# A change to a kernel

A Trainium2 kernel in raw Bass. Each change is traced through the code before it is run; then its result is given, and at the end why.

## The inputs

From the reference program:

~~~python
D_MODEL = 1024
BATCH = 1
SEQ = 2048
DEPTH = 1
HEAD_DIM = 64
ROPE_THETA = 10000.0
RMS_EPS = 1e-6
NEG_INF = -1e30
DIL_PAIRS = ((128, 1), (512, 4), (2048, 16))
DIL_HEADS = 4
DIL_TOTAL_HEADS = len(DIL_PAIRS) * DIL_HEADS
DIL_W = DIL_TOTAL_HEADS * HEAD_DIM
DIL_BLOCK = 64
SWA_Q_HEADS = 8
SWA_KV_HEADS = 2
SWA_WINDOW = 128
SWA_BLOCK = 128
SWA_QW = SWA_Q_HEADS * HEAD_DIM
SWA_KVW = SWA_KV_HEADS * HEAD_DIM
N_BRANCHES = 2
IN_SPLITS = tuple(int(v) for v in np.cumsum([DIL_W, DIL_W, DIL_W, SWA_QW, SWA_KVW, SWA_KVW, D_MODEL]))
IN_WIDTH = 3 * DIL_W + SWA_QW + 2 * SWA_KVW + N_BRANCHES * D_MODEL
MOE_GROUPS = 4
EXPERTS_PER_GROUP = 8
N_EXPERTS = MOE_GROUPS * EXPERTS_PER_GROUP
TOP_K = 2
D_EXPERT = 512
MOE_BLOCK = 128
N_MOD = 6
kernel_name = 'hybrid_dilated_swa_hmoe_adaln_encoder'
_drawn_inputs = setup_inputs
def setup_inputs(seed: int = 0) -> dict:
    key = jax.random.key(seed)
    ks = jax.random.split(key, 20)
    f32 = jnp.float32
    nrm = lambda k, shape, fan: jax.random.normal(k, shape, f32) * (fan ** -0.5)
    L, D = DEPTH, D_MODEL
    return {
        'x': jax.random.normal(ks[0], (BATCH, SEQ, D), f32),
        'c': jax.random.normal(ks[1], (BATCH, D), f32),
        'positions': jnp.broadcast_to(jnp.arange(SEQ, dtype=jnp.int32), (BATCH, SEQ)),
        'w_ada': nrm(ks[2], (L, D, N_MOD * D), D),
        'b_ada': 0.02 * jax.random.normal(ks[3], (L, N_MOD * D), f32),
        'g_mix': 1.0 + 0.05 * jax.random.normal(ks[4], (L, D), f32),
        'w_in': nrm(ks[5], (L, D, IN_WIDTH), D),
        'sink_logits': jax.random.normal(ks[6], (L, SWA_Q_HEADS), f32),
        'w_branch_a': nrm(ks[7], (L, DIL_HEADS * HEAD_DIM, D), DIL_HEADS * HEAD_DIM),
        'w_branch_b': nrm(ks[8], (L, SWA_QW, D), SWA_QW),
        'w_out': nrm(ks[9], (L, D, D), D),
        'g_ffn': 1.0 + 0.05 * jax.random.normal(ks[10], (L, D), f32),
        'w_group': nrm(ks[11], (L, D, MOE_GROUPS), D),
        'b_group': 0.01 * jax.random.normal(ks[12], (L, MOE_GROUPS), f32),
        'w_route': nrm(ks[13], (L, D, N_EXPERTS), D),
        'b_route': 0.01 * jax.random.normal(ks[14], (L, N_EXPERTS), f32),
        'w_expert_gate': nrm(ks[15], (L, N_EXPERTS, D, D_EXPERT), D),
        'w_expert_up': nrm(ks[16], (L, N_EXPERTS, D, D_EXPERT), D),
        'w_expert_down': nrm(ks[17], (L, N_EXPERTS, D_EXPERT, D), D_EXPERT),
        'g_final': 1.0 + 0.05 * jax.random.normal(ks[18], (D,), f32),
    }
def setup_inputs(seed=0):
    import zlib
    import numpy as np
    out = dict(_drawn_inputs(seed))
    spreads = {}
    factors = {'sink_logits': 8.0, 'b_group': 3.189, 'b_route': 3.824}
    for name, (base, spread) in spreads.items():
        noise = np.random.default_rng([zlib.crc32(name.encode()), seed]).standard_normal(out[name].shape)
        drawn = base * np.exp(spread * noise) if base else spread * noise
        out[name] = __import__('jax').numpy.asarray(drawn.astype(out[name].dtype))
    for name, factor in factors.items():
        out[name] = (out[name] * factor).astype(out[name].dtype)
    return out
~~~

## The kernel

This version passes the check below. Parts that the changes do not touch are left out, as marked.

~~~python
import numpy as np
import concourse.bass as bass
from concourse import mybir
from contextlib import ExitStack
F32 = mybir.dt.float32
F32R = mybir.dt.float32r
BF16 = mybir.dt.bfloat16
F16 = mybir.dt.float16
I32 = mybir.dt.int32
ALU = mybir.AluOpType
ACT = mybir.ActivationFunctionType
AX = mybir.AxisListType
ds = bass.ds
P = 128
SEQ = 2048
D = 1024
KD = D // P
TT = SEQ // P
HD = 64
HALF = HD // 2
# ... lines 21 to 23 left out
SCALE = HD ** -0.5
EPS = 1e-6
# ... lines 26 to 28 left out
E = 32
GROUPS = 4
PER_GROUP = E // GROUPS
DE = 512
KE = DE // P
BLK = 128
MAX_BLOCKS = SEQ * 2 // BLK + E
CHUNK = 512
PAD_ROWS = P
ROUND = 4
ROUNDS = SEQ // P // ROUND
FIRST_MOD = 4
LAG = ROUND + 1
# ... lines 42 to 50 stand in the diff
PASSES = 8
# ... lines 52 to 56 left out
STAT = HD + 2
OUT_K = 6
GATE_COLS = KD * 2 * P + OUT_K * P
CHUNKS = SEQ // CHUNK
TILES = CHUNK // P
NJOBS = 6
def wait(eng, sem, n):
    if not (isinstance(n, int) and n <= 0):
        eng.wait_ge(sem, n)
class Chain:
    def __init__(self, eng, sem):
        self.eng, self.sem, self.n = eng, sem, 0
# ... lines 69 to 74 left out
def two_pi_parts():
    rest, parts = 2 * np.pi, []
    for bits in (8, 10, 24):
        scale = 2.0 ** (bits - 1 - np.floor(np.log2(rest)))
# ... lines 79 to 84 left out
def body(nc, A, out, ctx):
# ... lines 86 to 94 left out
    class Plan:
        def __init__(self, at):
            self.at = at
        def __call__(self, name, shape, dt=F32):
            size = int(np.prod(shape[1:])) * {F32: 4, F32R: 4, I32: 4, BF16: 2, F16: 2}[dt]
            t = nc.alloc_sbuf_tensor_at("sb_" + name, shape, dt, offset=self.at)
            self.at += (size + 31) // 32 * 32
            return t
    base = nc.sbuf_base
# ... lines 104 to 110 stand in the diff
    hT = keep("hT", [P, KD, SEQ])
    after_hT = keep.at
# ... lines 113 to 116 left out
    cos_t = top("cos_t", [P, 3 * TT, HALF])
    sin_t = top("sin_t", [P, 3 * TT, HALF])
# ... lines 119 to 125 left out
    ang, turn = sin_t, cos_t
    m2 = Plan(after_hT)
# ... lines 128 to 133 stand in the diff
    kT_dil = m2("kT_dil", [P, SEQ + 2 * HD])
    v_dil = m2("v_dil", [P, TT + 1, P])
    kT_swa_at = m2.at
# ... lines 137 to 150 left out
    late_sum = [m2(f"late_sum{c}", [P, CHUNK]) for c in range(2)]
    late_row = m2("late_row", [1, CHUNK])
    assert m2.at <= top_start, (m2.at, top_start)
    in_swa = Plan(kT_swa_at + P * 4)
    late_bias = in_swa("late_bias", [1, CHUNK])
# ... lines 156 to 172 stand in the diff
    x_hi = [m4(f"x_hi{c}", [P, KD, CHUNK], F32R) for c in range(2)]
# ... lines 174 to 206 left out
    x_in = [m5(f"x_in{c}", [P, D]) for c in range(2)]
# ... lines 208 to 277 left out
    acc = m9("acc", [P, 2 * ROUND, D])
# ... lines 279 to 288 left out
    bank = [ctx.enter_context(nc.psum_tensor(f"bank{i}", [P, 512], F32)) for i in range(3)]
    S_ps = ctx.enter_context(nc.psum_tensor("S_ps", [P, 2, 512], F32))
    E_ps = ctx.enter_context(nc.psum_tensor("E_ps", [P, 2, 512], F32))
    O_ps = ctx.enter_context(nc.psum_tensor("O_ps", [P, 512], F32))
    PS = [bank[0], bank[1], bank[2], S_ps[:, 0, :], S_ps[:, 1, :], E_ps[:, 0, :], E_ps[:, 1, :], O_ps]
    sems = {}
    def sem(name):
        if name not in sems:
            sems[name] = ctx.enter_context(nc.semaphore(name))
        return sems[name]
# ... lines 299 to 301 left out
    block = ctx.enter_context(nc.Block())
# ... lines 303 to 324 left out
    def ring_count(e, j):
        first = 2 if j % RING >= 2 * RING - KD else 1
# ... lines 327 to 332 stand in the diff
        if isinstance(T, int) and T - after >= KD - 1 and (T - after) % KD == KD - 1 and (T - after) // KD < LATE_CHUNKS:
            return (T - after) // KD
        return None
# ... lines 336 to 359 left out
        for T in range(STEPS, STEPS + 3):
# ... lines 361 to 363 left out
    JOBS = ([(0, "b", k) for k in range(4)], [(u, "a", k) for k in range(2) for u in range(2)], [(1, "b", k) for k in range(4)],
# ... lines 365 to 367 left out
    JOB_STEP = 2
# ... lines 369 to 374 left out
    def _(sp):
        xv = A["x"].rearrange("a (t p) n -> p (a t) n", p=P)
        wq = A["w_qkv"].rearrange("n (k p) m -> p n k m", p=P)
# ... lines 378 to 389 stand in the diff
            sp.dma_start(late_w[m % 2][:].rearrange("p (a n) -> p a n", a=1), wv[:, k:k + 1, j * CHUNK:(j + 1) * CHUNK]).then_inc(sem(f"late_in{m % 2}"), 16)
        def late_offsets_in(i):
            wait(sp, sem("late_rows"), i)
            j = FIRST_MOD + i
            sp.dma_start(late_bias[:], A["b_ada"][0:1, j * CHUNK:(j + 1) * CHUNK]).then_inc(sem("g_in"), 16)
            if j // 2 == 4:
                sp.dma_start(late_gain[:], A["g_ffn"][0:1, (j % 2) * CHUNK:(j % 2 + 1) * CHUNK]).then_inc(sem("g_in"), 16)
        def late_out(i):
            sp.wait_ge(sem("late_rows"), i + 1)
            j = FIRST_MOD + i
            sp.dma_start(rows_d[j // 2:j // 2 + 1, (j % 2) * CHUNK:(j % 2 + 1) * CHUNK], late_row[:]).then_inc(sem("rows_out"), 16)
# ... lines 401 to 404 left out
            sp.dma_start(w_raw[c][:].rearrange("p (a b m) -> p a b m", a=1, b=1), wq[:, ds(n // TT, 1), ds(t // 2, 1), c * PIECE:(c + 1) * PIECE]).then_inc(sem(f"w_in{c}"), 16)
# ... lines 406 to 429 stand in the diff
            if late_piece(T) is not None and T + 1 < LATE:
                late_in(T + 1)
            if late_piece(T) is not None and T % KD == KD // 2:
# ... lines 433 to 435 left out
            if g is not None:
                S = T - 3
                s, t = (S // TT) % 2, tile_of(S)
                tok = first_token(g, t)
                for u in units(g):
                    sp.wait_ge(sem("o_done"), unit(g, S, u) + 1)
                    if g < 3:
                        d = dilation(g)
                        dst = o_dil[g:g + 1, ds(tok, P, step=d), ds(s * (2 * STAT), 2 * STAT)]
                        src = o_row[1 - c][u][:].rearrange("p h m -> p (h m)")
                        dst = dst.rearrange("a p m -> (a p) m")
                    else:
                        dst = o_swa[ds(tok, P), ds(s * 256 + u * 128, 128)].rearrange("p (h m) -> p h m", h=2)
                        src = o_row[1 - c][u][:, :, 0:HD]
# ... lines 450 to 534 left out
                sp.wait_ge(sem("gu_lo_ready"), k - RING + 1)
# ... lines 536 to 539 left out
                    sp.wait_ge(sem("gu_lo_ready"), KD * (e + 1) + j - RING + 1)
                elif isinstance(e, int) and e == 0:
                    sp.wait_ge(sem("gu_lo_ready"), KD - RING + j + 1)
                elif j < RING - KE:
                    sp.wait_ge(sem("gu_lo_ready"), KD * e + RING + j + 1)
                else:
                    sp.wait_ge(sem("dn_lo_ready"), KE * e - RING + j + 1)
# ... lines 547 to 554 left out
            sp.wait_ge(sem("dn_lo_ready"), KE * (E - 2) + k + 1)
            dn_piece(E - 1, k, (KD + k) % RING)
        sp.wait_ge(sem("dn_lo_ready"), KE * E)
        for t, row in ((gt2b, rows_d[5:6, :]), (gfb, A["g_final"].rearrange("(a n) -> a n", a=1))):
# ... lines 559 to 593 left out
    @block.gpsimd
# ... lines 595 to 601 stand in the diff
        for k in range(HALF):
            last = nc.gpsimd.memset(invf[:, k:k + 1], float(inv_freq[k]))
# ... lines 604 to 630 left out
        def lower_first(i):
# ... lines 632 to 644 stand in the diff
        for t, lo, hi in ((kT_dil, 0, HD), (kT_dil, HD + SEQ, 2 * HD + SEQ), (kT_swa, 0, P), (kT_swa, P + SEQ, 2 * P + SEQ)):
            ch(nc.gpsimd.memset(t[:, lo:hi], 0.0))
        ch(nc.gpsimd.memset(v_dil[0:HD, 0, :], 0.0))
# ... lines 648 to 720 left out
    def _(act):
        act.wait_ge(sem("c_in"), 16)
        nc.scalar.activation(c_sil[:], c_col[:], ACT.Silu).then_inc(sem("c_silu"), 1)
        def raise_tile(T, c, g):
            tok = first_token(g, tile_of(T))
            nc.scalar.activation(h_hi[c][:], hT[:, :, ds(tok, P, step=dilation(g))], ACT.Copy).then_inc(sem("h_hi_ready"), 1)
        def raise_piece(T, c):
# ... lines 728 to 731 left out
            nc.scalar.activation(w_hi[:, ds(k, 1), c * PIECE:(c + 1) * PIECE], raw, ACT.Copy).then_inc(sem("w_hi_ready"), 1)
# ... lines 733 to 761 stand in the diff
            act.wait_ge(sem("proj_done"), T + 1)
            wait(act, sem("rot_done"), T)
            t = tile_of(T)
            src = bank[c]
# ... lines 766 to 773 left out
        def step(T, c, gs, loads):
# ... lines 775 to 779 left out
            def probs_T(u):
# ... lines 781 to 783 left out
                src = E_ps[:, 0, :] if g3 < 3 else E_ps[:, :, 0:384]
                if g3 < 3:
                    src = src.rearrange("p (h w) -> p h w", h=2)
                nc.scalar.activation(eT[:, :, 0:w], src, ACT.Copy).then_inc(sem("eT_ready"), 1)
            def exponentials(u):
# ... lines 789 to 791 left out
                row = o_row[c][u]
                for h in range(2):
                    last = nc.scalar.activation(e_sb[u][:, h, 0:w], e_sb[u][:, h, 0:w], ACT.Exp, bias=row[:, h, HD:HD + 1],
                                                scale=SCALE, accum_out=row[:, h, HD + 1:HD + 2])
# ... lines 796 to 852 left out
        for q in range(CHUNKS):
            more = q + 1 < CHUNKS
            for n in range(KD):
# ... lines 856 to 869 left out
                    raise_chunk(q + 1, n, (q + 1) % 2)
                act.wait_ge(sem("merged"), N + 1)
                act.dma_start(mT_d[:, n:n + 1, q * CHUNK:(q + 1) * CHUNK], mg[c][:].rearrange("p (a s) -> p a s", a=1)).then_inc(sem(f"mT_out{c}"), 16)
        def high_out(k):
            act.wait_ge(sem(f"slot_in{k % 4}"), 16 * (MOD_LOADS + k // 4 + 1))
            nc.scalar.activation(wo_hi[:, k, :], wo_raw[k % 4][:], ACT.Copy).then_inc(sem("wo_hi_ready"), 1)
        high_out(0)
        def high_tile(t, c, i):
            act.wait_ge(sem(f"m_in{c}"), 16 * (i + 1))
            wait(act, sem("y_done"), t - 1)
            nc.scalar.activation(m_hi[c][:], m_in[c][:], ACT.Copy).then_inc(sem("m_hi_ready"), 1)
        def norm_tile(t, c):
            act.wait_ge(sem("x1_ready"), t + 1)
            nc.scalar.activation(sq2[:], x1[c][:], ACT.Square, accum_out=st2[:, 0:1]).then_inc(sem("sumsq"), 1)
            act.wait_ge(sem("meansq"), ROUNDS + t + 1)
            nc.scalar.activation(st2[:, 2:3], st2[:, 1:2], ACT.Sqrt).then_inc(sem("rms"), 1)
        def evict_tile(t):
            act.wait_ge(sem("h2T_done"), t + 1)
            for j in range(2):
                last = nc.scalar.activation(h2T[:, 4 * j:4 * j + 4, :], PS[4 + j][:].rearrange("p (k s) -> p k s", k=4), ACT.Copy)
# ... lines 890 to 911 left out
            nc.scalar.activation(t[:], t[:], ACT.Exp).then_inc(sem("exponentials"), 1)
# ... lines 913 to 921 stand in the diff
            for k in range(KE):
                slot = (KD + k) % RING
                act.wait_ge(sem(f"ring_in{slot}"), ring_count(e, KD + k) - extra)
                nc.scalar.activation(dn_hi[:, k, :], w_in[slot][:], ACT.Copy).then_inc(sem("dn_hi_ready"), 1)
# ... lines 926 to 932 left out
        def rows_out(g):
            act.wait_ge(sem("down_done"), g + 1)
            act.wait_ge(sem("y_free"), g + 1)
# ... lines 936 to 946 stand in the diff
            nc.scalar.activation(h_hiT[:], PS[6][:].rearrange("p (k s) -> p k s", k=KE), ACT.Copy).then_inc(sem("hT_high"), 1)
# ... lines 948 to 950 left out
        act.sem_inc(sem("y_ready"), 1)
# ... lines 952 to 972 stand in the diff
            act.wait_ge(sem(f"slot_in{r}"), 16 * (MOD_LOADS + OUT_LOADS) + 32 * (q + 1))
            wait(act, sem(f"out_stored{r}"), 16 * q)
            act.sem_inc(sem("last_waits"), 1)
            w0 = pair_w[:, ds(t, 1), 0:1].rearrange("p a b -> p (a b)")
            nc.scalar.activation(acc_row(t), yp[r][:, 0, :], ACT.Copy, scale=w0).then_inc(sem("first_weighed"), 1)
        def roots(q):
            act.wait_ge(sem("meansq"), ROUNDS + TT + q + 1)
            nc.scalar.activation(rms3[:], ms3[:], ACT.Sqrt).then_inc(sem("rms"), 1)
        def last_round(q, more):
            for r in range(ROUND):
# ... lines 983 to 989 left out
                wait(act, sem("sumsq"), 2 * TT + t)
                act.wait_ge(sem("acc_ready"), t + 1)
                act.sem_inc(sem("last_waits"), 1)
                nc.scalar.activation(sq3[:], acc_row(t), ACT.Square, accum_out=ssq3[:, r:r + 1]).then_inc(sem("sumsq"), 1)
# ... lines 994 to 999 left out
    @block.vector
# ... lines 1001 to 1025 stand in the diff
        pf = pos_f[:].rearrange("p (t a) -> p t a", a=1).broadcast_to([P, 3 * TT, HALF])
# ... lines 1027 to 1048 stand in the diff
            row = tile_of(S) + (0 if g == 3 else TT * g)
            nh = 4 if g < 3 else 5
            dve.wait_ge(sem("proj_evicted"), S + 1)
            wait(dve, sem("qkT_done"), S)
# ... lines 1053 to 1062 left out
        def late_add(m):
            i, k = m // KD, m % KD
            dve.wait_ge(sem(f"late_in{m % 2}"), 16 * (m // 2 + 1))
            wait(dve, sem("late_added"), m)
            acc, w, by = late_sum[i % 2][:], late_w[m % 2][:], c_sil[:, k:k + 1]
            if k == 0:
                wait(dve, sem("late_mm"), i - 1)
                ins = nc.vector.tensor_scalar(acc, w, by, None, ALU.mult)
            else:
                ins = nc.vector.scalar_tensor_tensor(acc, w, by, acc, ALU.mult, ALU.add)
            ins.then_inc(sem("late_added"), 1)
        def late_take(i):
            j = FIRST_MOD + i
            dve.wait_ge(sem("late_mm"), i + 1)
            dve.wait_ge(sem("g_in"), 32 + 16 * (i + 1) + 16 * min(max(j - 7, 0), 2))
            wait(dve, sem("rows_out"), 16 * i)
            ins = nc.vector.tensor_tensor(late_row[:], PS[4][0:1, :], late_bias[:], ALU.add)
            if j // 2 == 4:
                link(ins)
                ins = nc.vector.scalar_tensor_tensor(late_row[:], late_row[:], 1.0, late_gain[:], ALU.add, ALU.mult)
            ins.then_inc(sem("late_rows"), 1)
        def step(T, c, gs, loads):
            g1, g2, g3 = gs[2], gs[3], gs[4]
            if g1 is not None:
                S = T - 1
# ... lines 1088 to 1098 left out
                else:
# ... lines 1100 to 1105 stand in the diff
                    n = unit(g2, S, u)
# ... lines 1107 to 1109 left out
                    if g2 < 3:
                        src = S_ps[:, 0, :].rearrange("p (h w) -> p h w", h=2)
                        mk = mask_dil
                    else:
                        src, mk = S_ps[:, :, 0:384], mask_swa
# ... lines 1115 to 1131 left out
                if g3 is not None and u in units(g3):
                    S = T - 3
                    n = unit(g3, S, u)
                    row = o_row[1 - c][u]
                    dve.wait_ge(sem("pv_done"), n + 1)
                    src = O_ps[:, 0:P].rearrange("p (h m) -> p h m", h=2)
                    if g3 < 3:
                        nc.vector.tensor_copy(row[:, :, 0:HD], src).then_inc(sem("o_done"), 1)
                    else:
# ... lines 1141 to 1143 left out
                        nc.vector.reciprocal(rden[:], rden[:]).then_inc(sem("den_step"), 1)
                        dve.wait_ge(sem("den_step"), 2 * (n - SWA_T0) + 2)
                        rb = rden[:].rearrange("p (h a) -> p h a", a=1).broadcast_to([P, 2, HD])
# ... lines 1147 to 1156 stand in the diff
            at = (slice(None), ds(k, 1), ds(q * CHUNK, CHUNK))
            nc.vector.tensor_tensor(hT_lo[at], hT[at], x_hi[cc][:, ds(k, 1), :].bitcast(F32), ALU.subtract).then_inc(sem("x_lo_ready"), 1)
        def merge_link(ins, n):
            ins.then_inc(sem("merge_step"), 1)
            dve.wait_ge(sem("merge_step"), n)
        def merge_tile(j):
            n = 8 * j
            rows = od[j % 2][:].rearrange("p g (h m) -> p g h m", m=STAT)
# ... lines 1165 to 1183 left out
        def lower_rows(q):
            for b in range(3):
                dve.wait_ge(sem("o_hi_ready"), 3 * q + b + 1)
                at = (slice(None), slice(2 * b, 2 * b + 2), slice(None))
# ... lines 1188 to 1223 left out
            dve.wait_ge(sem("sumsq"), 1 * TT + t + 1)
            nc.vector.tensor_scalar(st2[:, 1:2], st2[:, 0:1], 1.0 / D, EPS, ALU.mult, ALU.add).then_inc(sem("meansq"), 1)
            dve.wait_ge(sem("rms"), ROUNDS + t + 1)
            nc.vector.reciprocal(st2[:, 3:4], st2[:, 2:3]).then_inc(sem("rstd"), 1)
            dve.wait_ge(sem("rstd"), ROUNDS + t + 1)
# ... lines 1229 to 1318 left out
        dve.sem_inc(sem("tables_ready"), 1)
        def gate_up_low(e, k, slot, count):
# ... lines 1321 to 1328 stand in the diff
                dve.wait_ge(sem("dn_hi_ready"), KE * e + k + 1)
                nc.vector.tensor_tensor(dn_lo[:, k, :], w_in[(KD + k) % RING][:], dn_hi[:, k, :].bitcast(F32), ALU.subtract).then_inc(sem("dn_lo_ready"), 1)
        def rows_low(g):
            dve.wait_ge(sem("xT_high"), g + 1)
# ... lines 1333 to 1342 stand in the diff
            gate_up_low(0, k, (k + 2 * RING - KD) % RING, k + 1)
# ... lines 1344 to 1361 stand in the diff
            steps_done = [0]
            def link3(ins):
                steps_done[0] += 1
                ins.then_inc(sem("last_step"), 1)
                dve.wait_ge(sem("last_step"), 2 * t + steps_done[0])
            w1 = pair_w[:, ds(t, 1), 1:2].rearrange("p a b -> p (a b)")
            row = acc_row(t)
# ... lines 1369 to 1373 left out
            dve.wait_ge(sem("sumsq"), 2 * TT + ROUND * (q + 1))
            nc.vector.tensor_scalar(ms3[:], ssq3[:], 1.0 / D, EPS, ALU.mult, ALU.add).then_inc(sem("meansq"), 1)
        def inverse_roots(q):
            dve.wait_ge(sem("rms"), ROUNDS + TT + q + 1)
            nc.vector.reciprocal(rstd3[:], rms3[:]).then_inc(sem("rstd"), 1)
            dve.wait_ge(sem("rstd"), ROUNDS + TT + q + 1)
# ... lines 1380 to 1403 left out
    @block.tensor
# ... lines 1405 to 1434 stand in the diff
                for a, (x, w) in enumerate(((h_hi, w_hi), (h_hi, w_lo), (h_lo, w_hi))):
                    last = nc.tensor.matmul(bank[c][:, 0:PASS_COLS].rearrange("p (a m) -> p a m", a=1), x[c][:, k, :], w[:, ds(row + k, 1), :], start=(k == 0 and a == 0), stop=(k == KD - 1 and a == 2))
            if ks[-1] == KD - 1:
                last.then_inc(sem("proj_done"), 1)
        def step(T, c, gs, loads):
            g, g1, g2, g3 = gs[1], gs[2], gs[3], gs[4]
            if g is not None:
                pe.wait_ge(sem("h_lo_ready"), T + 1)
                pe.wait_ge(sem("w_lo_ready"), TT * (T // TT) + TT)
                wait(pe, sem("proj_evicted"), T - 1)
                project(T, c, g, (0, 1, 2, 3))
            if late_due(T, 2) is not None:
# ... lines 1447 to 1453 stand in the diff
                if g1 < 3:
                    nc.tensor.transpose(tb[:, 0:P], qk_rot[:, 0:P], ident[:])
                    last = nc.tensor.transpose(tb[:, P:2 * P], qk_rot[:, P:2 * P], ident[:])
# ... lines 1457 to 1464 left out
            for u in (0, 1):
# ... lines 1466 to 1473 left out
                if g2 is not None and u in units(g2):
                    S = T - 2
# ... lines 1476 to 1493 left out
                if g3 is not None and u in units(g3):
                    S = T - 3
# ... lines 1496 to 1619 left out
        def turn_rows(g):
            pe.wait_ge(sem("xg_in"), 16 * (g + 1))
            wait(pe, sem("xT_ready"), g)
            for k in range(KD):
                last = nc.tensor.transpose(PS[2 + k // 4][:, (k % 4) * P:(k % 4 + 1) * P], xg[:, k * P:(k + 1) * P], ident[:])
# ... lines 1625 to 1633 stand in the diff
                                                start=(k == 0 and a == 0), stop=(k == KD - 1 and a == 2))
# ... lines 1635 to 1643 stand in the diff
                                                start=(k == 0 and a == 0), stop=(k == KE - 1 and a == 2))
# ... lines 1645 to 1657 left out
        with pe.Fori(1, total - 1) as g:
            turn_rows(g + 1)
            e_was = expert(g - 1)
# ... lines 1661 to 1669 left out
def kernel(**inputs):
# ... lines 1671 to 1679 left out
    def columns(*runs):
# ... lines 1681 to 1695 left out
    for n, v in laid.items():
        arrays[f"in_{n}"] = v = _np.ascontiguousarray(v)
        A[n] = nc.dram_tensor(f"in_{n}", v.shape, _mybir.dt.from_np(v.dtype), kind="ExternalInput").ap()
# ... lines 1699 to 1702 left out
~~~

## The check

Each version is built for the chip and then run in the instruction-level simulator with its race detector on. The run must end, and the outputs must be finite and agree with the reference within bounds. A version can fail by a data race, a semaphore race, a deadlock, NaN or inf, wrong values, a read of memory that it has not written, or a refusal by the build. The simulator fills memory that was never written with NaN and refuses most reads of bytes that still belong to an earlier tile.

## Change 1, to the kernel above

~~~diff
--- before.py
+++ after.py
@@ -42,9 +42,13 @@
 RING = 6
 PIECES = KD + KE
 assert PIECES == 2 * RING
+EARLY, LATER = range(KD // 2), range(KD // 2, KD)
 MOD_CHUNKS = N_MOD * D // CHUNK
 MOD_HALVES = 2 * FIRST_MOD
-MOD_LOADS = MOD_HALVES // 4
+WADA = 3
+MOD_LOADS = 0
+XBUF = 3
+POOL_ROWS = ((1, 3), (1, 3), (1, 3), (3,))
 LATE_CHUNKS = MOD_CHUNKS - FIRST_MOD
 LATE = LATE_CHUNKS * KD
 OUT_LOADS = KD // 4
@@ -104,7 +108,8 @@
     base = (base + 31) // 32 * 32
     keep = Plan(base)
     ident = keep("ident", [P, P])
-    ones_col = keep("ones_col", [P, 1])
+    columns = keep("columns", [P, 3])
+    ones_col, eps_col, half_pi = (columns[:, i:i + 1] for i in range(3))
     c_sil = keep("c_sil", [P, KD])
     A1 = keep("A1", [P, KD])
     B1 = keep("B1", [P, KD])
@@ -128,6 +133,7 @@
     w_raw = [m2(f"w_raw{c}", [P, PIECE]) for c in range(2)]
     w_hi = m2("w_hi", [P, 2 * KD, PASS_COLS], F32R)
     first_pass_end = m2.at + KD * PASS_COLS * 4
+    w_lo_at = m2.at
     w_lo = m2("w_lo", [P, 2 * KD, PASS_COLS], F32R)
     h_hi = [m2(f"h_hi{c}", [P, KD, P], F32R) for c in range(2)]
     h_lo = [m2(f"h_lo{c}", [P, KD, P], F32R) for c in range(2)]
@@ -156,17 +162,18 @@
     late_gain = in_swa("late_gain", [1, CHUNK])
     m0 = Plan(first_pass_end)
     w_first = m0("w_first", [P, KD, PASS_COLS])
+    wada = [m0(f"wada{r}", [P, KD // 2, CHUNK]) for r in range(WADA)]
     c_col = m0("c_col", [P, KD])
     bias_col = m0("bias_col", [P, 2 * KD])
     gain_col = m0("gain_col", [P, KD])
-    wada = [m0(f"wada{r}", [P, KD // 2, CHUNK]) for r in range(4)]
-    x_round = [m0(f"x_round{c}", [P, ROUND, D]) for c in range(2)]
-    xn = [m0(f"xn{c}", [P, D]) for c in range(2)]
-    sq1 = m0("sq1", [P, D])
-    ssq1 = m0("ssq1", [P, ROUND])
-    ms1 = m0("ms1", [P, ROUND])
-    rms1 = m0("rms1", [P, ROUND])
-    rstd1 = m0("rstd1", [P, ROUND])
+    x_round = [m0(f"x_round{c}", [P, ROUND, D]) for c in range(XBUF)]
+    ssq1 = m0("ssq1", [P, TT])
+    rms1 = m0("rms1", [P, TT])
+    rstd1 = m0("rstd1", [P, TT])
+    in_lo = Plan(w_lo_at)
+    sq1 = in_lo("sq1", [P, D])
+    mod_sum = [in_lo(f"mod_sum{c}", [P, CHUNK]) for c in range(2)]
+    assert in_lo.at <= first_pass_end
     assert m0.at <= top_start, (m0.at, top_start)
     m4 = Plan(after_hT)
     hT_lo = Plan(after_hT - KD * SEQ * 4)("hT_lo", [P, KD, SEQ], F32R)
@@ -327,6 +334,9 @@
         return 16 * (first + 2 * e + j // RING + 1)
     def group_of(T):
         return min(max(T, 0) // TILES_PER_GROUP, 3)
+    TURN_BANKS = 7
+    def turn_bank(n):
+        return PS[(0, 1, 3, 4, 5, 6, 7)[n % TURN_BANKS]][:]
     def late_piece(T):
         return T if isinstance(T, int) and 0 <= T < LATE else None
     def late_due(T, after):
@@ -378,12 +388,11 @@
         wv = A["w_ada"].rearrange("a (k p) n -> p (a k) n", p=P)
         def ada_half(n):
             j, h = n // 2, n % 2
-            wait(sp, sem("mod_mm"), n - 3)
-            sp.dma_start(wada[n % 4][:], wv[:, h * (KD // 2):(h + 1) * (KD // 2), j * CHUNK:(j + 1) * CHUNK]).then_inc(sem(f"slot_in{n % 4}"), 16)
+            wait(sp, sem("mod_added"), (KD // 2) * (n - WADA + 1))
+            sp.dma_start(wada[n % WADA][:], wv[:, h * (KD // 2):(h + 1) * (KD // 2), j * CHUNK:(j + 1) * CHUNK]).then_inc(sem(f"slot_in{n % WADA}"), 16)
         def x_in_round(q):
-            for r in range(2):
-                wait(sp, sem(f"xn_ready{r}"), ROUND // 2 * (q - 1))
-            sp.dma_start(x_round[q % 2][:], xv[:, ROUND * q:ROUND * (q + 1), :]).then_inc(sem(f"x_in{q % 2}"), 16)
+            wait(sp, sem("xT_done"), KD * (q - XBUF + 1))
+            sp.dma_start(x_round[q % XBUF][:], xv[:, ROUND * q:ROUND * (q + 1), :]).then_inc(sem(f"x_in{q % 2}"), 16)
         def late_in(m):
             wait(sp, sem("late_added"), m - 1)
             j, k = FIRST_MOD + m // KD, m % KD
@@ -406,24 +415,25 @@
         sp.dma_start(c_col[:], A["c"].rearrange("a (k p) -> p (a k)", p=P), allow_slow_non_contiguous=True).then_inc(sem("c_in"), 16)
         sp.dma_start(bias_col[:], A["b_ada"][0:1, 0:2 * D].rearrange("a (j p) -> p (a j)", p=P), allow_slow_non_contiguous=True).then_inc(sem("g_in"), 16)
         sp.dma_start(gain_col[:], A["g_mix"][0:1, :].rearrange("a (j p) -> p (a j)", p=P), allow_slow_non_contiguous=True).then_inc(sem("g_in"), 16)
-        x_in_round(0)
         pos = A["positions"]
         sp.dma_start(pos_i[:, 0:TT], pos.rearrange("a (t i) -> i (a t)", i=P), allow_slow_non_contiguous=True).then_inc(sem("pos_in"), 16)
         for r in range(4):
             sp.dma_start(pos_i[:, TT + 4 * r:TT + 4 * r + 4], pos.rearrange("a (b i r) -> r i (a b)", i=P, r=4)[r], allow_slow_non_contiguous=True).then_inc(sem("pos_in"), 16)
         sp.dma_start(pos_i[:, 2 * TT:3 * TT], pos.rearrange("a (i r) -> i (a r)", i=P)).then_inc(sem("pos_in"), 16)
         sp.dma_start(sink_bc[:], A["sink_logits"][0:1, :].broadcast_to([P, SWA_HEADS])).then_inc(sem("pos_in"), 16)
+        x_in_round(0)
+        x_in_round(1)
         for n in range(MOD_HALVES):
             ada_half(n)
-        x_in_round(1)
+        x_in_round(2)
+        x_in_round(3)
         for h in range(2):
             rows = slice(h * (KD // 2), (h + 1) * (KD // 2))
             sp.dma_start(w_first[:, rows, :].rearrange("p (a k) m -> p a k m", a=1), wq[:, 0:1, rows, :]).then_inc(sem(f"w_in{h}"), 16)
+        sp.wait_ge(sem("h_all"), TT)
+        sp.wait_ge(sem("h_all_act"), TT)
         for n in range(TT, TT + 2):
             piece(n, n % 2)
-        x_in_round(2)
-        x_in_round(3)
-        sp.wait_ge(sem("h_all"), TT)
         late_in(0)
         def step(T, c, gs, loads):
             g = gs[4]
@@ -595,7 +605,9 @@
     def _(pool):
         ch = Chain(pool, sem("pool_chain"))
         ch(nc.gpsimd.memset(ident[:], 0.0))
-        ch(nc.gpsimd.memset(ones_col[:], 1.0))
+        ch(nc.gpsimd.memset(ones_col, 1.0))
+        ch(nc.gpsimd.memset(eps_col, EPS))
+        ch(nc.gpsimd.memset(half_pi, float(np.pi / 2)))
         ch.join()
         nc.gpsimd.affine_select(out=ident[:], in_=ident[:], compare_op=ALU.not_equal, fill=1.0, base=0,
                                 pattern=[[-1, P]], channel_multiplier=1).then_inc(sem("ident_ready"), 1)
@@ -632,13 +644,23 @@
             pool.wait_ge(sem("w_hi_ready"), 4 * (i + 1))
             rows = slice(2 * i, 2 * i + 2)
             nc.gpsimd.tensor_tensor(w_lo[:, rows, :], w_first[:, rows, :], w_hi[:, rows, :].bitcast(F32), ALU.subtract).then_inc(sem("w_lo_ready"), 4)
-        for t in range(1, TT, 2):
-            pool.wait_ge(sem("rstd"), t // ROUND + 1)
-            wait(pool, sem("xT_done"), t - 1)
-            nc.gpsimd.tensor_scalar(xn[1][:], x_round[t // ROUND % 2][:, t % ROUND, :], rstd1[:, t % ROUND:t % ROUND + 1], None, ALU.mult).then_inc(sem("xn_ready1"), 1)
-            if t >= TT // 2:
-                lower_first((t - TT // 2) // 2)
+        def scale_rows(q):
+            pool.wait_ge(sem("rstd"), q + 1)
+            for r in POOL_ROWS[q]:
+                row = x_round[q % XBUF][:, r, :]
+                nc.gpsimd.tensor_scalar(row, row, rstd1[:, ROUND * q + r:ROUND * q + r + 1], None, ALU.mult).then_inc(sem("xn_pool"), 1)
+        scale_rows(0)
+        pool.wait_ge(sem("turned"), 1)
+        lim = 3.1415925
+        nc.gpsimd.tensor_scalar(ang[:], ang[:], lim, -lim, ALU.min, ALU.max).then_inc(sem("reduced"), 1)
+        for q in range(1, ROUNDS):
+            scale_rows(q)
+        pool.wait_ge(sem("sumsq"), TT)
+        pool.wait_ge(sem("mod_mm"), FIRST_MOD)
+        for i in range(KD // 2):
+            lower_first(i)
         pool.wait_ge(sem("h_all"), TT)
+        pool.wait_ge(sem("h_all_act"), TT)
         lower_tile(0, 0, 0)
         for q in qst:
             ch(nc.gpsimd.memset(q[:], 0.0))
@@ -733,29 +755,49 @@
         def squares(q):
             act.wait_ge(sem(f"x_in{q % 2}"), 16 * (q // 2 + 1))
             for r in range(ROUND):
-                wait(act, sem("sumsq"), ROUND * q + r)
-                nc.scalar.activation(sq1[:], x_round[q % 2][:, r, :], ACT.Square, accum_out=ssq1[:, r:r + 1]).then_inc(sem("sumsq"), 1)
-            act.wait_ge(sem("meansq"), q + 1)
-            nc.scalar.activation(rms1[:], ms1[:], ACT.Sqrt).then_inc(sem("rms"), 1)
-        def scale_row(t):
-            act.wait_ge(sem("rstd"), t // ROUND + 1)
-            wait(act, sem("xT_done"), t - 1)
-            nc.scalar.activation(xn[0][:], x_round[t // ROUND % 2][:, t % ROUND, :], ACT.Copy, scale=rstd1[:, t % ROUND:t % ROUND + 1]).then_inc(sem("xn_ready0"), 1)
+                t = ROUND * q + r
+                wait(act, sem("sumsq"), t)
+                nc.scalar.activation(sq1[:], x_round[q % XBUF][:, r, :], ACT.Square, accum_out=ssq1[:, t:t + 1]).then_inc(sem("sumsq"), 1)
+            act.wait_ge(sem("sumsq"), ROUND * (q + 1))
+            at = slice(ROUND * q, ROUND * (q + 1))
+            nc.scalar.activation(rms1[:, at], ssq1[:, at], ACT.Sqrt, bias=eps_col, scale=1.0 / D).then_inc(sem("rms"), 1)
+        def scale_rows(q):
+            act.wait_ge(sem("rstd"), q + 1)
+            for r in range(ROUND):
+                if r not in POOL_ROWS[q]:
+                    row = x_round[q % XBUF][:, r, :]
+                    nc.scalar.activation(row, row, ACT.Copy, scale=rstd1[:, ROUND * q + r:ROUND * q + r + 1]).then_inc(sem("xn_act"), 1)
+        def take_blocks(q):
+            act.wait_ge(sem("columns"), 1)
+            for k in range(1, KD, 2):
+                act.wait_ge(sem("xT_done"), KD * q + k + 1)
+                nc.scalar.activation(hT[:, k, q * CHUNK:(q + 1) * CHUNK], turn_bank(KD * q + k), ACT.Identity, bias=B1[:, k:k + 1], scale=A1[:, k:k + 1]).then_inc(sem("h_all_act"), 1)
         def raise_first(i):
             act.wait_ge(sem(f"w_in{i // 2}"), 16)
             rows = slice(2 * i, 2 * i + 2)
             nc.scalar.activation(w_hi[:, rows, :], w_first[:, rows, :], ACT.Copy).then_inc(sem("w_hi_ready"), 4)
-        for q in range(ROUNDS):
-            squares(q)
-            if q == 1:
-                act.wait_ge(sem("reduced"), 2)
-                nc.scalar.activation(sin_t[:], ang[:], ACT.Sin).then_inc(sem("angles_ready"), 1)
-                nc.scalar.activation(cos_t[:], turn[:], ACT.Sin).then_inc(sem("angles_ready"), 1)
-            for r in range(0, ROUND, 2):
-                scale_row(ROUND * q + r)
-                if q >= 2:
-                    raise_first(2 * (q - 2) + r // 2)
+        act.wait_ge(sem("ident_ready"), 1)
+        squares(0)
+        scale_rows(0)
+        squares(1)
+        scale_rows(1)
+        act.wait_ge(sem("reduced"), 1)
+        nc.scalar.activation(turn[:], ang[:], ACT.Abs).then_inc(sem("reduced"), 1)
+        act.wait_ge(sem("reduced"), 2)
+        nc.scalar.activation(sin_t[:], ang[:], ACT.Sin).then_inc(sem("angles_ready"), 1)
+        nc.scalar.activation(cos_t[:], turn[:], ACT.Sin, bias=half_pi, scale=-1.0).then_inc(sem("angles_ready"), 1)
+        take_blocks(0)
+        squares(2)
+        scale_rows(2)
+        take_blocks(1)
+        squares(3)
+        scale_rows(3)
+        take_blocks(2)
+        for i in range(KD // 2):
+            raise_first(i)
+        take_blocks(3)
         act.wait_ge(sem("h_all"), TT)
+        act.wait_ge(sem("h_all_act"), TT)
         raise_tile(0, 0, 0)
         act.wait_ge(sem("attn_consts"), 1)
         def take_projection(T, c, g):
@@ -913,9 +955,9 @@
         def gate_up_high(e, k, slot, count):
             act.wait_ge(sem(f"ring_in{slot}"), count)
             nc.scalar.activation(gu[:, ds(gu_row(e, 0, k), 1), :], w_in[slot][:].rearrange("p (a n) -> p a n", a=1), ACT.Copy).then_inc(sem("gu_hi_ready"), 1)
-        def next_expert_high(g, e):
+        def next_expert_high(g, e, pieces):
             wait(act, sem("gu_done"), g)
-            for j in range(KD):
+            for j in pieces:
                 gate_up_high(e + 1, j, j % RING, ring_count(e, j))
         def down_high(g, e, extra=0):
             wait(act, sem("down_done"), g)
@@ -936,11 +978,12 @@
             for j in range(2):
                 last = nc.scalar.activation(y_sb[:, j * 512:(j + 1) * 512], PS[4 + j][:], ACT.Copy)
             last.then_inc(sem("y_ready"), 1)
-        def block(g):
+        def block_head(g):
             act.wait_ge(sem("gu_done"), g + 1)
             wait(act, sem("hT_done"), g)
             nc.scalar.activation(hg[:], PS[0][:], ACT.Silu).then_inc(sem("silu_done"), 1)
             rows_T(g + 1)
+        def block_tail(g):
             if not isinstance(g, int):
                 rows_out(g - 1)
             act.wait_ge(sem("hT_done"), g + 1)
@@ -952,21 +995,27 @@
         act.wait_ge(sem("tables_ready"), 1)
         total = act.value_load(ends[0:1, E - 1:E], min_val=E, max_val=MAX_BLOCKS)
         rows_T(0)
-        next_expert_high(0, 0)
-        block(0)
+        block_head(0)
+        next_expert_high(0, 0, range(KD))
+        block_tail(0)
         down_high(0, 0)
         with act.Fori(1, total) as g:
             e = act.value_load(expert_of[0:1, ds(g, 1)], min_val=0, max_val=E - 1)
             e_was = act.value_load(expert_of[0:1, ds(g - 1, 1)], min_val=0, max_val=E - 1)
             with act.If(e_was < e):
                 with act.If(e < E - 1):
-                    next_expert_high(g, e)
-            block(g)
-            with act.If(e_was < e):
-                with act.If(e < E - 1):
+                    next_expert_high(g, e, EARLY)
+                    block_head(g)
+                    next_expert_high(g, e, LATER)
+                    block_tail(g)
                     down_high(g, e)
                 with act.Else():
+                    block_head(g)
+                    block_tail(g)
                     down_high(g, e, 16)
+            with act.Else():
+                block_head(g)
+                block_tail(g)
         rows_out(total - 1)
         def weigh(q, r):
             t = ROUND * q + r
@@ -1001,25 +1050,34 @@
     def _(dve):
         ch = Chain(dve, sem("dve_chain"))
         link = lambda ins: (ch(ins), ch.join())
+        def add_chunk(j):
+            for k in range(KD):
+                n, m = 2 * j + k // (KD // 2), KD * j + k
+                if k % (KD // 2) == 0:
+                    dve.wait_ge(sem(f"slot_in{n % WADA}"), 16 * (n // WADA + 1))
+                wait(dve, sem("mod_added"), m)
+                acc, w, by = mod_sum[j % 2][:], wada[n % WADA][:, k % (KD // 2), :], c_sil[:, k:k + 1]
+                if k == 0:
+                    wait(dve, sem("mod_mm"), j - 1)
+                    ins = nc.vector.tensor_scalar(acc, w, by, None, ALU.mult)
+                else:
+                    ins = nc.vector.scalar_tensor_tensor(acc, w, by, acc, ALU.mult, ALU.add)
+                ins.then_inc(sem("mod_added"), 1)
         def take_columns():
-            dve.wait_ge(sem("mod_mm"), MOD_HALVES)
+            dve.wait_ge(sem("mod_mm"), FIRST_MOD)
             dve.wait_ge(sem("g_in"), 32)
             link(nc.vector.tensor_tensor(B1[:], bank[2][:, 0:KD], bias_col[:, 0:KD], ALU.add))
             link(nc.vector.tensor_tensor(A1[:], bank[2][:, KD:2 * KD], bias_col[:, KD:2 * KD], ALU.add))
             link(nc.vector.scalar_tensor_tensor(A1[:], A1[:], 1.0, gain_col[:], ALU.add, ALU.mult))
+            dve.sem_inc(sem("columns"), 1)
         def row_stats(q):
-            dve.wait_ge(sem("sumsq"), ROUND * (q + 1))
-            nc.vector.tensor_scalar(ms1[:], ssq1[:], 1.0 / D, EPS, ALU.mult, ALU.add).then_inc(sem("meansq"), 1)
             dve.wait_ge(sem("rms"), q + 1)
-            for r in range(2):
-                wait(dve, sem(f"xn_ready{r}"), ROUND // 2 * q)
-            nc.vector.reciprocal(rstd1[:], rms1[:]).then_inc(sem("rstd"), 1)
-        def take_tile(t):
-            dve.wait_ge(sem("xT_done"), t + 1)
-            for k in range(KD):
-                src = PS[3 + 2 * (t % 2) + k // 4][:, (k % 4) * P:(k % 4 + 1) * P]
-                last = nc.vector.tensor_scalar(hT[:, k, t * P:(t + 1) * P], src, A1[:, k:k + 1], B1[:, k:k + 1], ALU.mult, ALU.add)
-            last.then_inc(sem("h_all"), 1)
+            at = slice(ROUND * q, ROUND * (q + 1))
+            nc.vector.reciprocal(rstd1[:, at], rms1[:, at]).then_inc(sem("rstd"), 1)
+        def take_blocks(q):
+            for k in range(0, KD, 2):
+                dve.wait_ge(sem("xT_done"), KD * q + k + 1)
+                nc.vector.tensor_scalar(hT[:, k, q * CHUNK:(q + 1) * CHUNK], turn_bank(KD * q + k), A1[:, k:k + 1], B1[:, k:k + 1], ALU.mult, ALU.add).then_inc(sem("h_all"), 1)
         dve.wait_ge(sem("pos_in"), 112)
         dve.wait_ge(sem("invf_ready"), 1)
         link(nc.vector.tensor_copy(pos_f[:], pos_i[:]))
@@ -1027,22 +1085,24 @@
         fr = invf[:].rearrange("p (a f) -> p a f", a=1).broadcast_to([P, 3 * TT, HALF])
         link(nc.vector.tensor_tensor(ang[:], pf, fr, ALU.mult))
         link(nc.vector.tensor_scalar(turn[:], ang[:], float(1 / (2 * np.pi)), MAGIC, ALU.mult, ALU.add))
-        row_stats(0)
         link(nc.vector.tensor_scalar(turn[:], turn[:], -MAGIC, None, ALU.add))
         for part in PI2:
             link(nc.vector.scalar_tensor_tensor(ang[:], turn[:], -part, ang[:], ALU.mult, ALU.add))
-        lim = 3.1415925
-        nc.vector.tensor_scalar(ang[:], ang[:], lim, -lim, ALU.min, ALU.max).then_inc(sem("reduced"), 1)
-        dve.wait_ge(sem("reduced"), 1)
-        link(nc.vector.scalar_tensor_tensor(turn[:], ang[:], -1.0, ang[:], ALU.mult, ALU.max))
-        nc.vector.tensor_scalar(turn[:], turn[:], -1.0, float(np.pi / 2), ALU.mult, ALU.add).then_inc(sem("reduced"), 1)
+        dve.sem_inc(sem("turned"), 1)
         link(nc.vector.tensor_scalar(nsink[:], sink_bc[:], -1.0, None, ALU.mult))
+        row_stats(0)
+        dve.wait_ge(sem("c_silu"), 1)
+        add_chunk(0)
         row_stats(1)
+        for j in range(1, FIRST_MOD):
+            add_chunk(j)
         take_columns()
-        for t in range(TT):
-            take_tile(t)
-            if t % ROUND == ROUND - 1 and t // ROUND + 2 < ROUNDS:
-                row_stats(t // ROUND + 2)
+        take_blocks(0)
+        take_blocks(1)
+        row_stats(2)
+        take_blocks(2)
+        row_stats(3)
+        take_blocks(3)
         dve.wait_ge(sem("attn_consts"), 1)
         dve.wait_ge(sem("angles_ready"), 2)
         def rotary(S, g):
@@ -1100,6 +1160,10 @@
                     nc.vector.tensor_copy(kT_swa[0:HD, ds(P + t * P, P)], tb[0:HD, 2 * P:3 * P])
                     last = nc.vector.tensor_copy(kT_swa[HD:P, ds(P + t * P, P)], tb[0:HD, 2 * P:3 * P])
                 last.then_inc(sem("qk_ready"), 1)
+            if late_piece(T) is not None:
+                late_add(T)
+            if late_due(T, 3) is not None:
+                late_take(late_due(T, 3))
             for u in (0, 1):
                 if g2 is not None and u in units(g2):
                     S = T - 2
@@ -1147,10 +1211,6 @@
                         nc.vector.tensor_tensor(row[:, :, 0:HD], src, rb, ALU.mult).then_inc(sem("o_done"), 1)
             if gs[1] == 3 and g2 != 3:
                 rotary(T, 3)
-            if late_piece(T) is not None:
-                late_add(T)
-            if late_due(T, 3) is not None:
-                late_take(late_due(T, 3))
         schedule(dve, step)
         def lower_chunk(q, k, cc):
             dve.wait_ge(sem("x_hi_ready"), KD * q + k + 1)
@@ -1321,8 +1381,8 @@
             dve.wait_ge(sem("gu_hi_ready"), count)
             raw = w_in[slot][:].rearrange("p (a n) -> p a n", a=1)
             nc.vector.tensor_tensor(gu[:, ds(gu_row(e, 1, k), 1), :], raw, gu[:, ds(gu_row(e, 0, k), 1), :].bitcast(F32), ALU.subtract).then_inc(sem("gu_lo_ready"), 1)
-        def next_expert_low(e):
-            for j in range(KD):
+        def next_expert_low(e, pieces):
+            for j in pieces:
                 gate_up_low(e + 1, j, j % RING, KD * (e + 1) + j + 1)
         def down_low(e):
             for k in range(KE):
@@ -1333,10 +1393,11 @@
             for j in range(2):
                 last = nc.vector.tensor_tensor(x_loT[:, 4 * j:4 * j + 4, :], PS[2 + j][:].rearrange("p (k s) -> p k s", k=4), x_hiT[:, 4 * j:4 * j + 4, :].bitcast(F32), ALU.subtract)
             last.then_inc(sem("xT_ready"), 1)
-        def block(g):
+        def block_head(g):
             dve.wait_ge(sem("silu_done"), g + 1)
             nc.vector.tensor_tensor(hg[:], hg[:], PS[1][:], ALU.mult).then_inc(sem("h_ready"), 1)
             rows_low(g + 1)
+        def block_tail(g):
             dve.wait_ge(sem("hT_high"), g + 1)
             nc.vector.tensor_tensor(h_loT[:], PS[6][:].rearrange("p (k s) -> p k s", k=KE), h_hiT[:].bitcast(F32), ALU.subtract).then_inc(sem("hT_ready"), 1)
         for k in range(KD):
@@ -1344,18 +1405,25 @@
         dve.wait_ge(sem("tables_ready"), 1)
         total = dve.value_load(ends[0:1, E - 1:E], min_val=E, max_val=MAX_BLOCKS)
         rows_low(0)
-        next_expert_low(0)
-        block(0)
+        block_head(0)
+        next_expert_low(0, range(KD))
+        block_tail(0)
         down_low(0)
         with dve.Fori(1, total) as g:
             e = dve.value_load(expert_of[0:1, ds(g, 1)], min_val=0, max_val=E - 1)
             e_was = dve.value_load(expert_of[0:1, ds(g - 1, 1)], min_val=0, max_val=E - 1)
             with dve.If(e_was < e):
                 with dve.If(e < E - 1):
-                    next_expert_low(e)
-            block(g)
-            with dve.If(e_was < e):
+                    next_expert_low(e, EARLY)
+                    block_head(g)
+                    next_expert_low(e, LATER)
+                with dve.Else():
+                    block_head(g)
+                block_tail(g)
                 down_low(e)
+            with dve.Else():
+                block_head(g)
+                block_tail(g)
         dve.wait_ge(sem("rows_in"), 112)
         def total_row(q, r):
             t = ROUND * q + r
@@ -1405,30 +1473,30 @@
     def _(pe):
         pe.wait_ge(sem("ident_ready"), 1)
         pe.wait_ge(sem("c_silu"), 1)
-        def mod_chunk(j):
-            for h in range(2):
-                n = 2 * j + h
-                pe.wait_ge(sem(f"slot_in{n % 4}"), 16 * (n // 4 + 1))
+        def mod_columns(j):
+            pe.wait_ge(sem("mod_added"), KD * (j + 1))
             for c in range(CHUNK // P):
-                col = bank[2][:, 4 * j + c:4 * j + c + 1]
-                for k in range(KD):
-                    w = wada[(2 * j + k // (KD // 2)) % 4][:, k % (KD // 2), c * P:(c + 1) * P]
-                    last = nc.tensor.matmul(col, w, c_sil[:, k:k + 1], start=(k == 0), stop=(k == KD - 1))
-            last.then_inc(sem("mod_mm"), 2)
-        def turn_first(t):
-            pe.wait_ge(sem(f"xn_ready{t % 2}"), t // 2 + 1)
-            wait(pe, sem("h_all"), t - 1)
-            for k in range(KD):
-                last = nc.tensor.transpose(PS[3 + 2 * (t % 2) + k // 4][:, (k % 4) * P:(k % 4 + 1) * P], xn[t % 2][:, k * P:(k + 1) * P], ident[:])
-            last.then_inc(sem("xT_done"), 1)
-        for j in range(FIRST_MOD):
-            mod_chunk(j)
-            if j == 1:
-                turn_first(0)
-                turn_first(1)
-        for t in range(2, TT):
-            turn_first(t)
+                last = nc.tensor.matmul(bank[2][:, 4 * j + c:4 * j + c + 1], mod_sum[j % 2][:, c * P:(c + 1) * P], ones_col, start=True, stop=True)
+            last.then_inc(sem("mod_mm"), 1)
+        def turn_blocks(q, ks):
+            pe.wait_ge(sem("xn_pool"), sum(len(rows) for rows in POOL_ROWS[:q + 1]))
+            pe.wait_ge(sem("xn_act"), sum(ROUND - len(rows) for rows in POOL_ROWS[:q + 1]))
+            for k in ks:
+                n = KD * q + k
+                if n >= TURN_BANKS:
+                    pe.wait_ge(sem("h_all_act" if (n - TURN_BANKS) % 2 else "h_all"), (n - TURN_BANKS) // 2 + 1)
+                for r in range(ROUND):
+                    last = nc.tensor.transpose(turn_bank(n)[:, r * P:(r + 1) * P], x_round[q % XBUF][:, r, k * P:(k + 1) * P], ident[:])
+                last.then_inc(sem("xT_done"), 1)
+        mod_columns(0)
+        turn_blocks(0, range(TURN_BANKS))
+        for j in range(1, FIRST_MOD):
+            mod_columns(j)
+        turn_blocks(0, range(TURN_BANKS, KD))
+        for q in range(1, ROUNDS):
+            turn_blocks(q, range(KD))
         pe.wait_ge(sem("h_all"), TT)
+        pe.wait_ge(sem("h_all_act"), TT)
         def project(T, c, g, ks):
             row = ((T // TT) % 2) * KD
             for k in ks:
@@ -1447,7 +1515,7 @@
                 i = late_due(T, 2)
                 pe.wait_ge(sem("late_added"), KD * (i + 1))
                 wait(pe, sem("late_rows"), i)
-                nc.tensor.matmul(PS[4][0:1, :], ones_col[:], late_sum[i % 2][:], start=True, stop=True).then_inc(sem("late_mm"), 1)
+                nc.tensor.matmul(PS[4][0:1, :], ones_col, late_sum[i % 2][:], start=True, stop=True).then_inc(sem("late_mm"), 1)
             if g1 is not None:
                 pe.wait_ge(sem("rot_done"), T)
                 tb = bank[2]
@@ -1625,9 +1693,9 @@
             last.then_inc(sem("xgT_done"), 1)
         def gate_up(g, e):
             pe.wait_ge(sem("xT_ready"), g + 1)
-            pe.wait_ge(sem("gu_lo_ready"), KD * (e + 1))
             wait(pe, sem("h_ready"), g)
             for k in range(KD):
+                pe.wait_ge(sem("gu_lo_ready"), KD * e + k + 1)
                 for j in range(2):
                     for a, (x, part) in enumerate(((x_hiT, 0), (x_hiT, 1), (x_loT, 0))):
                         last = nc.tensor.matmul(PS[j][:].rearrange("p (a n) -> p a n", a=1), x[:, k, :], gu[:, ds(gu_row(e, part, k), 1), j * DE:(j + 1) * DE],
@@ -1635,9 +1703,9 @@
             last.then_inc(sem("gu_done"), 1)
         def down(g, e):
             pe.wait_ge(sem("hT_ready"), g + 1)
-            pe.wait_ge(sem("dn_lo_ready"), KE * (e + 1))
             pe.wait_ge(sem("y_ready"), g + 1)
             for k in range(KE):
+                pe.wait_ge(sem("dn_lo_ready"), KE * e + k + 1)
                 for j in range(2):
                     for a, (x, w) in enumerate(((h_hiT, dn_hi), (h_hiT, dn_lo), (h_loT, dn_hi))):
                         last = nc.tensor.matmul(PS[4 + j][:], x[:, k, :], w[:, k, j * 512:(j + 1) * 512],
~~~

### Trace

1. Hunks in order.
   - Constants: WADA=3, MOD_LOADS 2→0, XBUF=3, POOL_ROWS.
   - `columns` replaces `ones_col`, and adds `eps_col` and `half_pi`.
   - m0 is laid out anew; `sq1` and `mod_sum` go into w_lo's first half.
   - `turn_bank` gives seven PSUM banks.
   - SP: `ada_half` on `slot_in{n % 3}`, x rounds in three buffers, new `h_all_act` waits.
   - Pool: memsets, `scale_rows`, the clamp of `ang`, `lower_first` moved later.
   - ACT: squares with eps bias, no `meansq` wait, Abs/Sin, `take_blocks`.
   - ACT, DVE, PE: expert blocks split into head and tail, with waits per piece.
   - DVE: `add_chunk`, no `ms1`/`meansq`, `take_blocks`, late work moved earlier.
   - PE: `mod_columns`, `turn_blocks`.

2. Space. Old wada + x_round + xn + sq1 = 32768+32768+8192+4096 = 77824 bytes. New wada + x_round = 24576+49152 = 73728. The statistics stay 64 bytes or less each. In w_lo, 4096+2·2048 = 8192 bytes sit below `first_pass_end`. No shortage.

3. Does `lower_first` overwrite `sq1` or `mod_sum` in use? Pool waits `sumsq` >= 16, the last square, and `mod_mm` >= 4, the last read of `mod_sum`. Closed by those two waits.

4. Constants: `eps_col` and `half_pi` are memset, `ch.join()` follows, then `ident_ready`. ACT waits `ident_ready` before `squares(0)`. Written before read.

5. x rounds. Round 2 uses x_round[2] and `x_in0` with `wait(sp, ..., 8*(2-3+1))` = 0, so no wait of its own. Can its increment satisfy `squares(0)`'s wait of 16? SP has first passed `ada_half(3)`, which waits `mod_added` >= 4. That needs `add_chunk(0)`, after `row_stats(0)`, after `rms` 1, after `squares(0)`. Ordered. Round 3 waits `xT_done` >= 8, so the reads of x_round[0] are over; `ada_half(7)` waits `mod_added` >= 20, which follows `row_stats(1)` and so `squares(1)`. Ordered too.

6. wada slots. n=3 waits 4 adds, n=4 waits 8, n=7 waits 20, each the last read of that slot's previous half. DVE waits 16*(n//3+1): n=0 16, n=3 32, n=6 48 on `slot_in0`. Front phase consistent. Totals left behind: slot_in0 48 (n=0,3,6), slot_in1 48 (1,4,7), slot_in2 32 (2,5), slot_in3 0.

7. Transposes. Block n goes to one of banks 0,1,3..7; `bank[2]` holds the columns. n=7 reuses block 0's bank and waits `h_all` >= 1. n=8 waits `h_all_act` >= 1 (block 1). n=31 reuses block 24 and waits `h_all` >= 13, block 24 being the thirteenth even one. Both count to 16. Rows: Pool 2,4,6,7, ACT 2,4,6,9, matching the sums. PE runs the columns before block 7, so `take_columns` can finish: no cycle. The waits keep DVE, ACT and PE on different banks at any one time.

8. Angles. DVE raises `turned` after its linked chain, Pool clamps and raises `reduced` to 1, ACT's Abs raises it to 2, then Sin. `turn` is rewritten only after DVE has finished with it. Closed.

9. Reuse of m0 by `h_hi`, `h_lo`, `late_w`: ACT, Pool and SP wait for both `h_all` and `h_all_act`; all x_round reads precede `xT_done`. w_first is read by Pool before Pool's own wait, and it coincides with w_lo's second half, not with h_hi. Closed.

10. Late work moved on DVE: `late_take` now reads PS[4] earlier in the step, still after `late_mm`; PE's late matmul precedes the u loop in the same step. No new cycle is seen.

11. Experts. The first block runs head, next expert's eight pieces, tail on both ACT and DVE. In the loop both take EARLY, head, LATER, tail when e_was < e and e < 31, and head, tail otherwise. PE waits KD*e+k+1 per piece, reaching KD*(e+1) at k=7. Counts agree.

12. MOD_LOADS=0 against the leftovers in step 6. The unchanged line in `high_out(k)` is `act.wait_ge(sem(f"slot_in{k % 4}"), 16 * (MOD_LOADS + k // 4 + 1))`. Formerly 8 halves over 4 slots left 32 each and the wait for k=0 was 48. Now `high_out(0)` waits 16 on a semaphore already at 48 from wada. Could something else order the read of `wo_raw[0]` after its DMA? The loader is among the lines left out, but the ACT code goes from the `merged` wait and mT store straight to `high_out(0)`, and the printed load wait is this one. The Trainium skill's page on DMA says that only the full completion count shows that data has landed; here that count would be 64. k=1 (48 against 16) and k=2 (32 against 16) are equally loose; only slot 3 fits. A cleared semaphore would contradict the old offset of 2. So ACT's read and the DMA write of `wo_raw[0]` have nothing between them.

13. The same semaphores in `weigh`: r=0 waits 16*2+32*(q+1) = 64 at q=0, whereas 48+32+64 = 144 would be the full value. Loose again.

14. `meansq`. The removed `row_stats` line gave its first four increments; no added line gives them. The unchanged `norm_tile` waits `ROUNDS + t + 1` = 5 at t=0. DVE raises it once after `sumsq` and then waits `rms` >= 5, which ACT gives only after `meansq`. Value 1 against 5: both would stop there for ever. `rms`, `rstd` and `sumsq` still get 4, 4 and 16, so only `meansq` is short.

15. Ranking. Two faults stand. The wait of step 12 belongs to the output weights, in ACT's stream before `norm_tile`; it is void on every schedule, so the race detector should meet the `wo_raw` read first. The standstill of step 14 comes later and would be the outcome only if that read were somehow ordered by unseen lines. The forecast is a data race, with a hang as the second possibility.

Verdict before the run: it fails with a data race (chance of passing: 2 in 100).

### Result

The version read memory that it had not written, or went out of bounds.

~~~text
RuntimeError: Attempt to read data for sbuf tensor sb_wo_raw0_151 (id: 108) accessed memory that's potentially conflicting with
  - sb_hT_lo_121 (line 104, 
~~~

## Trying a fix

Step 12 found it: `sb_wo_raw0_151` (id 108) is read by `high_out(0)` before its load lands, so its bytes still count as `sb_hT_lo_121`'s; the message breaks off after "(line 104,". Step 13 is the same slip, and step 14's `meansq` shortage is separate; the patch mends all three.

~~~diff
--- before.py
+++ after.py
@@ -390,5 +390,5 @@
             j, h = n // 2, n % 2
             wait(sp, sem("mod_added"), (KD // 2) * (n - WADA + 1))
-            sp.dma_start(wada[n % WADA][:], wv[:, h * (KD // 2):(h + 1) * (KD // 2), j * CHUNK:(j + 1) * CHUNK]).then_inc(sem(f"slot_in{n % WADA}"), 16)
+            sp.dma_start(wada[n % WADA][:], wv[:, h * (KD // 2):(h + 1) * (KD // 2), j * CHUNK:(j + 1) * CHUNK]).then_inc(sem(f"wada_in{n % WADA}"), 16)
         def x_in_round(q):
             wait(sp, sem("xT_done"), KD * (q - XBUF + 1))
@@ -1055,5 +1055,5 @@
                 n, m = 2 * j + k // (KD // 2), KD * j + k
                 if k % (KD // 2) == 0:
-                    dve.wait_ge(sem(f"slot_in{n % WADA}"), 16 * (n // WADA + 1))
+                    dve.wait_ge(sem(f"wada_in{n % WADA}"), 16 * (n // WADA + 1))
                 wait(dve, sem("mod_added"), m)
                 acc, w, by = mod_sum[j % 2][:], wada[n % WADA][:, k % (KD // 2), :], c_sil[:, k:k + 1]
@@ -1075,4 +1075,5 @@
             at = slice(ROUND * q, ROUND * (q + 1))
             nc.vector.reciprocal(rstd1[:, at], rms1[:, at]).then_inc(sem("rstd"), 1)
+            dve.sem_inc(sem("meansq"), 1)
         def take_blocks(q):
             for k in range(0, KD, 2):
~~~

With `wada_in0` to `wada_in2`, every `slot_in` starts at 0, which `MOD_LOADS = 0` assumes: `high_out(0)` waits 16 and `weigh` waits 64 at q=0, both full counts. Four increments in `row_stats` restore the `ROUNDS` offset that `norm_tile` and `roots` add, so `norm_tile(0)` can reach 5. Three more semaphores are a small cost. The remaining risk is a later fault in the expert blocks or in left-out lines that the early stop hid. Chance of passing: 85 in 100.

The patched version passed the check.

The run bears out the patch as a whole: it cures the fault and gives up no part of the change. Neither part was run alone, so no run shows that the `meansq` increments are needed, and the patched version was not run on a chip. Those four increments only keep an offset alive; dropping `ROUNDS` from the `meansq` waits in `norm_tile` and `roots` would serve by the printed lines. That `high_out` and `weigh` wait for full counts rests on left-out loads.

## Why change 1 failed

A cumulative wait by itself protects a buffer only if whatever else can have been counted on its semaphore leaves it short until the buffer's own load completes. In the first kernel `MOD_HALVES // 4` = 2 matched four slots left at 32 each, so the wait of 48 needed the new load; three slots with an offset of 0 lost that.

A chip could go wrong too: the Trainium skill's DMA page says only the full completion count shows that data has landed, so ACT could convert stale bytes into `wo_hi` (not run).

The trace in hindsight. Step 12 reached the cause, with correct counts. Step 15 chose the wrong kind of failure: it said "the race detector should meet the `wo_raw` read first" and assumed an unordered read must be reported as a race. The check also refuses a read of bytes that still belong to an earlier tile. The wait was already met by the `wada` loads, so the read could come before any write under the name `wo_raw[0]`. In this code, where Plans reuse offsets, that pointed to a refused read.

Step 13 has a wrong sum. `OUT_LOADS` is `KD // 4` = 2, so the full value for r=0, q=0 is 48+32+32 = 112, not 144. With the output loads in, the slot already holds 80 against the wait of 64, so "loose" stands.

Step 14's second fault is real by the printed code (no run reached it): `meansq` reaches 1 where `norm_tile` waits for 5. It overlooked the same offset in `roots`.

To carry over. When a change alters what is counted on a reused semaphore, or the offset that its later waits add, recount the value left on it against each later wait. If such a wait is already met and the buffer lies over an older one, consider a refused read of the old tile's bytes before a reported race.
